# A change to a kernel

A Trainium2 kernel in raw Bass. Each change is traced through the code before it is run; then its result is given, and at the end why.

## The inputs

From the reference program:

~~~python
D_MODEL = 2048
BATCH = 1
SEQ = 256
DEPTH = 2
GRID_W = 64
CTX_LEN = 256
HD = 64
H_A = 8
D_A = H_A * HD
H_B = 12
HKV_B = 4
D_B = H_B * HD
KV_B = HKV_B * HD
H_C = 6
NOPE_C = 128
ROPE_DIM = 64
QK_C = NOPE_C + ROPE_DIM
V_C = 128
D_C = H_C * V_C
Q_LORA = 768
KV_LORA = 512
D_MIX = D_A + D_B + D_C
N_IN = 3 * D_A + D_B + 2 * KV_B + Q_LORA + KV_LORA + ROPE_DIM + D_MIX
NA_ROWS = 8
NA_COLS = 16
SW_WINDOW = 128
SW_BLOCK = 128
Q_BLOCK = 128
ROPE_BASE = 10000.0
ADA_SCALE = 0.5
EPS = 1e-6
NEG_INF = -1e30
DEPTH_2 = 1
N_META = 16
POOL_WIDTH = D_MODEL
POOL_WINDOWS = (2, 4, 8, 16)
N_POOL_GROUPS = len(POOL_WINDOWS)
POOL_GROUP = POOL_WIDTH // N_POOL_GROUPS
CONV_WIDTH = D_MODEL
CONV_K = 3
N_BRANCHES = 2
FFN_HIDDEN = ((8 * D_MODEL // 3 + 255) // 256) * 256
IN_PROJ_WIDTH = POOL_WIDTH + 3 * CONV_WIDTH + N_BRANCHES * D_MODEL
_drawn_inputs = setup_inputs
def setup_inputs(seed=0):
    out = dict(first_inputs(seed))
    for name, value in second_inputs(seed + 1).items():
        if name != "x":
            out[name + "_2"] = value
    return out
def setup_inputs(seed=0):
    import zlib
    import numpy as np
    out = dict(_drawn_inputs(seed))
    spreads = {}
    factors = {'norm_w': 8.0,
     'b_ada': 8.0,
     'qn_a': 8.0,
     'kn_a': 8.0,
     'rpb_a': 8.0,
     'qn_b': 8.0,
     'kn_b': 8.0,
     'sink_b': 8.0,
     'qa_norm': 8.0,
     'kva_norm': 8.0,
     'w_qb': 3.327,
     'qn_c': 8.0,
     'kn_c': 8.0,
     'norm_mix_g_2': 2.993,
     'b_gate_2': 8.0,
     'pool_scale_2': 47.021,
     'norm_ffn_g_2': 20.173,
     'norm_final_g_2': 7.772}
    for name, (base, spread) in spreads.items():
        noise = np.random.default_rng([zlib.crc32(name.encode()), seed]).standard_normal(out[name].shape)
        drawn = base * np.exp(spread * noise) if base else spread * noise
        out[name] = __import__('jax').numpy.asarray(drawn.astype(out[name].dtype))
    for name, factor in factors.items():
        out[name] = (out[name] * factor).astype(out[name].dtype)
    return out
~~~

## The kernel

This version passes the check below. Parts that the changes do not touch are left out, as marked.

~~~python
import concourse.bass as bass
import numpy as np
from concourse import mybir
F32 = mybir.dt.float32
F32R = mybir.dt.float32r
ALU = mybir.AluOpType
ACT = mybir.ActivationFunctionType
AXX = mybir.AxisListType.X
P = 128
D = 2048
DT = D // P
L = 256
DEPTH = 2
HD = 64
H_A, H_B, H_C = 8, 12, 6
# ... lines 16 to 18 left out
GRID_W, NA_COLS, NA_ROWS = 64, 16, 8
SW = 128
META = 16
N2 = META + L
FFN = 5632
FT = FFN // P
# ... lines 25 to 28 left out
CH = 1024
RAW = 4
RING = 3
# ... lines 32 to 43 left out
    at, out = 0, {}
# ... lines 45 to 56 left out
class Sig:
# ... lines 58 to 60 left out
    def up(self, *keys):
        self.n += self.step
        for k in keys:
            self.table[k if isinstance(k, tuple) else (k,)] = self.n
        return self.sem, self.step
    def at(self, *key):
        return self.sem, self.table[key] if Sig.known else 0
    def last(self):
        return self.sem, self.n
class Quiet:
    def then_inc(self, sem, step):
        return self
    def wait_ge(self, sem, n):
        return self
    def emit(self, *args, **kwargs):
        return self
    matmul = transpose = activation = tensor_tensor = tensor_scalar = scalar_tensor_tensor = emit
    tensor_copy = tensor_reduce = tensor_tensor_reduce = reciprocal = memset = dma_start = emit
class Group:
    def __init__(self, kind, layer, index, kt, width, cols, n, x, pieces, source, ready=None):
        self.kind, self.layer, self.index, self.kt, self.width, self.cols = kind, layer, index, kt, width, cols
        self.n, self.x, self.pieces, self.source, self.ready = n, x, pieces, source, ready
# ... lines 83 to 88 stand in the diff
def layer_groups(l):
    qa, ka, va = 0, 512, 1024
    qb, kb, vb = 1536, 2304, 2560
    cq, ckv, kpe, z = 2816, 3584, 4096, 4160
    nq = L if l else 2 * L
    tq, tk = nq // P, 4
# ... lines 95 to 100 left out
    for kind, cols, tt in (("ckv", cols_of(ckv, 512), tk), ("cq0", cols_of(cq, 512), tq),
                           ("cq1", cols_of(cq + 512, 256) + hb[8:], tq),
                           ("kvb", cols_of(kb, 256) + cols_of(vb, 256), tk), ("qb", hb[:8], tq),
                           ("ka", cols_of(ka, 512), tk), ("qa", cols_of(qa, 512), tq),
                           ("va", cols_of(va, 512), tk)):
# ... lines 106 to 116 left out
def tail_groups():
    def span(a):
        return [(a, a + 512)]
    mix, ffn = [], []
# ... lines 121 to 144 left out
        self.kind, self.tile = UNITS[unit]
# ... lines 146 to 161 left out
        self.queue, self.at, self.left = [], 0, {}
# ... lines 163 to 185 left out
        for g, after in zip(groups, groups[1:] + [None]):
# ... lines 187 to 221 left out
def make_plan():
# ... lines 223 to 225 left out
    mix, ffn = tail_groups()
# ... lines 227 to 290 left out
def build(nc, d):
# ... lines 292 to 298 left out
    a_ev, v_ev, p_ev, e_ev = sig("a_ev"), sig("v_ev"), sig("p_ev"), sig("e_ev")
# ... lines 300 to 314 left out
        at = place[0]
# ... lines 316 to 318 left out
    def sb(name, shape, dt, at):
        return nc.alloc_sbuf_tensor_at("sb_" + name, list(shape), dt, offset=at)
# ... lines 321 to 335 left out
    whi = own("whi", [P, RING, CH], F32R)
    whi_f = sb("whi_f", [P, RING, CH], F32, place[0] - 4 * RING * CH)
    wlo = own("wlo", [P, RING, CH], F32R)
    TB = 2048
    block = region(16 * TB * 2 + 32 * TB + 1024 + 12 * TB)
    HB = 16 * TB
    HH = sb("hi", [P, DT, 512], F32R, block)
    HL = sb("lo", [P, DT, 512], F32R, block + HB)
    HF = sb("hi_f", [P, DT, 512], F32, block)
    LF = sb("lo_f", [P, DT, 512], F32, block + HB)
    bias = [sb(f"bias{t}", [P, 9, 256], F32, block + HB + 3 * TB + t * 9 * 1024) for t in range(2)]
    t_at = block + 2 * HB
    T = sb("T", [P, 32, 512], F32, t_at)
    TR = sb("T_r", [P, 32, 512], F32R, t_at)
    VB = sb("vb", [P, 4, 256], F32, t_at + T_VB * TB)
    VA = sb("va", [P, 4, 512], F32, t_at + T_VA * TB)
    VC = sb("vc", [P, 4, 768], F32, block + 6 * TB)
    KP = sb("kp", [P, 4, HD], F32, t_at + 32 * TB)
    s_at = t_at + 32 * TB + 1024
    SC = sb("scr", [P, 12, 512], F32, s_at)
    SR = sb("scr_r", [P, 12, 512], F32R, s_at)
    PB = sb("p", [P, 2, 2, 512], F32, s_at)
    PT0 = sb("pt", [P, 2, 4, 256], F32, s_at + 4 * TB)
# ... lines 359 to 375 stand in the diff
    RES = sb("res", [P, DT, N2], F32, res_at)
    T2 = sb("tmp2", [P, 8, N2 + 16], F32, block + 3 * NB)
    T3 = sb("tmp3", [P, 4, N2], F32, t3_at)
    T4 = sb("tmp4", [P, 4, N2], F32, hn_at)
    SCALED = sb("scaled", [P, DT, L], F32, hn_at + 4 * N2 * 4)
    CV = sb("cv", [P, 4, N2 + 2], F32, block + 5 * NB)
    PS = nc.alloc_psum_tensor("ps", [P, 8, 512], F32)
# ... lines 383 to 385 left out
    def Pm(name, i, n=1):
        a = PARAM[name][0] + i
        return param[:, a:a + n]
# ... lines 389 to 413 left out
    def parts(g, k):
# ... lines 415 to 419 left out
            return ckv_parts(k)
        if g.x in ("hn", "latent"):
            a = 0 if g.kind == "ffn" else N2 - g.n
            return NH[:, k, a:a + g.n], NL[:, k, a:a + g.n]
        if g.x == "pooled":
# ... lines 425 to 430 stand in the diff
        return whi_f[:, idle_split[t.layer] % RING, 512 * h:512 * h + t.nk]
    idle_split = [next(g.m0 + LEAD for g in pl.groups if g.kind == "wout" and g.layer == l) for l in range(DEPTH)]
    def pt_of(t, h):
        if t.stream:
            return PTC[:, h, :, :]
        if t.layer and t.unit % 2:
            return T[:, T_QA:T_QA + 4, 256:512] if h else T[:, T_QB:T_QB + 4, 256:512]
        return PT0[:, h, :, :]
    def arow_of(g):
        return SC[:, 11, :] if g < ADA_FIRST else HF[:, 15, :]
    ada_opens = {8: 0, 20: 1}
    def ada_bank(g):
# ... lines 443 to 449 stand in the diff
                "kvb": (T_KB, Pm("kn_b", l))}
    heads_at = {"qa": (0, 8), "ka": (0, 8), "qb": (0, 8), "cq1": (256, 4), "kvb": (0, 4)}
    rope_kind = {"qb": 0, "cq1": 0, "kvb": 1}
    def squares_of(tag):
        if tag == "x":
# ... lines 455 to 457 left out
        if tag == 1:
            return T[:, 0, :], [T[:, 2, :], T[:, 3, :]], N2, 3, DT - 4
        if tag == "wo":
            return T2[:, 0, 0:N2], [T2[:, 2, 0:N2], T2[:, 3, 0:N2]], L, 3, DT - 4
# ... lines 462 to 468 left out
    def sync_engine(SP):
        SP.dma_start(param[:, :], d["param"]).then_inc(*param_in.up("in"))
        for n, what in enumerate(pl.loads):
            s = n % RAW
            if n >= RAW:
# ... lines 474 to 476 left out
                else:
                    SP.wait_ge(*lo.at(was[0].id, was[1]))
# ... lines 479 to 488 left out
    def tensor_engine(PE):
        def ada_chunk(g, c, n):
# ... lines 491 to 497 left out
            for j in range(2):
                k = 2 * c + j
                t = 32 * (k % 4)
                mm = PE.matmul(PS[t:t + 32, ada_bank(g), :], cond[:, k, :], raw[:, n % RAW, 512 * j:512 * j + 512],
                               start=k < 4, stop=k >= 12, tile_position=(0, t))
            mm.then_inc(*ada_used.up((g, c)))
        def ada_turn(g):
            PE.wait_ge(*a_ev.at("arow", g))
            for m in range(4):
                mm = PE.matmul(PS[:, ada_bank(g), 2 * m:2 * m + 2], arow_of(g)[:, m * P:(m + 1) * P], C("sum4"),
                               start=True, stop=True)
            mm.then_inc(*e_ev.up(("ada", g)))
        def mean(tag, buf, first, last, *keys):
            n, bank = squares_of(tag)[2:4]
            for t, a, w in token_tiles(n):
                mm = PE.matmul(PS[0:w, bank, t:t + 1], buf[:, a:a + w], C("mean"), start=first and t == 0, stop=last,
                               skip_group_check=True)
            mm.then_inc(*e_ev.up(*keys))
        def rstd_rows(tag):
            n, bank = squares_of(tag)[2:4]
            PE.wait_ge(*v_ev.at("recip", tag))
            for t, a, w in token_tiles(n):
                mm = PE.matmul(PS[:, bank, a:a + w], ssq[0:w, 0, t:t + 1].to_broadcast([w, P]), ident[0:w, 0:w],
                               start=True, stop=True)
            mm.then_inc(*e_ev.up(("rows", tag)))
        def ready(g, k):
# ... lines 524 to 533 left out
            elif g.ready == "pooled":
                PE.wait_ge(*v_ev.at("pooled", 4 * g.index + k))
            elif g.ready in ("conv", "mixed"):
                PE.wait_ge(*v_ev.at(g.ready, k))
            elif g.ready == "ffn":
                PE.wait_ge(*v_ev.at("ffn", k))
        def banks_left(g):
            for e in drains[g.kind]:
                PE.wait_ge(*{"a": a_ev, "v": v_ev, "p": p_ev}[e].at("free", g.id))
# ... lines 543 to 545 left out
        def chunk(g, c):
            m = g.m0 + c
            s = m % RING
            PE.wait_ge(*lo.at(g.id, c))
            if c == 0 and g.starts:
                banks_free(g)
            if c == 0 and g.kind == "wout" and g.index < 2:
                attention_left(g.layer, g.index)
            ks = range(c * g.kpc, min(g.kt, (c + 1) * g.kpc))
            for j, k in enumerate(ks):
                ready(g, k)
                if k == g.kt - 1 and g.after is not None:
# ... lines 558 to 564 stand in the diff
                        xt = slice(P * t, P * t + P)
                        PE.matmul(o, xh[:, xt], wh, start=k == 0, stop=False)
                        PE.matmul(o, xh[:, xt], wl, start=False, stop=False)
                        mm = PE.matmul(o, xl[:, xt], wh, start=False, stop=k == g.kt - 1)
                else:
                    for t in range(g.width // P):
                        o = PS[:, g.base + t, 0:g.n]
                        w = slice(w0 + t * P, w0 + t * P + P)
                        if g.kind == "kpe":
                            PE.matmul(o, whi[:, s, w], xh, start=k == 0, stop=False)
                            mm = PE.matmul(o, whi[:, s, w], xl, start=False, stop=k == g.kt - 1)
                            continue
                        PE.matmul(o, whi[:, s, w], xh, start=k == 0, stop=False)
                        PE.matmul(o, whi[:, s, w], xl, start=False, stop=False)
                        mm = PE.matmul(o, wlo[:, s, w], xh, start=False, stop=k == g.kt - 1)
            mm.then_inc(*used.up((g.id, c), *([("done", g.id)] if c == g.nch - 1 else [])))
        def evac(g, p):
            l = g.layer
            if g.kind == "kpe":
                if p == 0:
                    PE.wait_ge(*a_ev.at("kpt", l))
                    for t in range(4):
                        mm = PE.matmul(PS[:, g.base, t * P:t * P + HD], SC[:, 7, t * P:(t + 1) * P], C("fold"), start=True,
                                       stop=True)
                    mm.then_inc(*e_ev.up(("kpt", l)))
            elif g.kind in X_KINDS and g.kind != "va":
# ... lines 591 to 601 left out
                if g.kind in ("wqb", "wkvb"):
# ... lines 603 to 605 left out
                    mm = PE.transpose(PS[:, b, 2 * P:3 * P], r[:, 0:P], ident)
                else:
                    for i in range(2 if g.kind == "kvb" else 4):
                        mm = PE.transpose(PS[:, b, i * P:i * P + P], q[:, i * P:i * P + P], ident)
                mm.then_inc(*e_ev.up(("pb", *key)))
            elif g.kind in ("wout", "wo", "down"):
# ... lines 612 to 614 left out
                if k == npool:
                    PE.wait_ge(*p_ev.at("sq", tag, npool - 1))
                    PE.wait_ge(*v_ev.at("free", before_last(g).id))
# ... lines 618 to 623 left out
        def attention_left(l, half):
            slots = slots_of(l)
            last = len(slots) - 1
            if half == 0:
                PE.wait_ge(*maxed.at(l, last, 1))
            else:
                PE.wait_ge(*v_copied.at(l, last))
                PE.wait_ge(*a_copied.at(l, last))
                PE.wait_ge(*y_made.at(l, slots[last].unit, slots[last].stream))
                PE.wait_ge(*v_ev.at("ada", 19 if l == 0 else 23))
        def score(l, slots, s):
# ... lines 635 to 643 left out
            half = [slice(64 * h, 64 * h + 64) for h in range(2)]
# ... lines 645 to 658 left out
        def values(l, slots, s):
# ... lines 660 to 666 left out
            if t.kind == "C":
                for h in range(2):
                    a = P * (2 * t.tile + h)
                    for i, kt in enumerate(kts):
                        mm = PE.matmul(PS[:, O_BANK, 256 * h:256 * h + 256], VC[:, kt, a:a + P], pt_of(t, h)[:, i, :],
                                       start=i == 0, stop=i == len(kts) - 1)
            else:
                v, a = (VA, P * t.tile) if t.kind == "A" else (VB, P * (t.tile // 3))
                for i, kt in enumerate(kts):
                    for h in range(2):
                        o = PS[64 * h:64 * h + 64, O_BANK, 256 * t.stream:256 * t.stream + 256]
                        mm = PE.matmul(o, v[:, kt, a + 64 * h:a + 64 * h + 64], pt_of(t, h)[:, i, :], start=i == 0,
                                       stop=i == len(kts) - 1)
            mm.then_inc(*valued.up((l, t.unit, t.stream)))
        def att(l, slots, s):
            if s >= 4 and slots[s - 4].ends_stream:
                values(l, slots, s - 4)
            if 2 <= s < len(slots) + 2:
                t = slots[s - 2]
                for h in range(2):
# ... lines 687 to 689 left out
                    for kt in range(t.nk // P):
                        mm = PE.transpose(PS[:, 4 + h, kt * P:kt * P + P], p_of(t, h)[:, kt * P:kt * P + P], ident)
                    mm.then_inc(*turned.up((l, s - 2, h)))
# ... lines 693 to 724 left out
    O_BANK = 6
# ... lines 726 to 741 left out
    def scalar_engine(AC):
        def split(m):
# ... lines 744 to 750 left out
            if m >= RING:
                was = pl.splits[m - RING]
                AC.wait_ge(*used.at(was[0].id, was[1]))
            AC.activation(whi[:, s, 0:width], raw[:, r, 0:width], ACT.Copy).then_inc(*hi.up((g.id, c)))
        def ada_row(g):
# ... lines 756 to 758 left out
            AC.activation(arow_of(g), PS[:, ada_bank(g), :], ACT.Copy).then_inc(*a_ev.up(("arow", g)))
# ... lines 760 to 771 left out
        def root(tag):
# ... lines 773 to 776 left out
            if rest:
                ins = AC.activation(ssq[0:rest, 0, full:full + 1], PS[0:rest, bank, full:full + 1], ACT.Sqrt,
                                    bias=C("eps", rest))
            ins.then_inc(*a_ev.up(("root", tag)))
        def make_h(l, k):
# ... lines 782 to 785 left out
            for t in range(2):
                c = slice(256 * t, 256 * t + 256)
                ins = AC.activation(SC[:, 3 + i, c], SC[:, 1 + i, c], ACT.Identity, bias=ada[:, 48 * l + k, t:t + 1])
            ins.then_inc(*a_ev.up(("hb", l, k)))
            AC.wait_ge(*a_ev.last())
            if k == 0 and l:
                AC.wait_ge(*used.at("done", layer_last[l - 1].id))
            AC.activation(HH[:, k, :], SC[:, 3 + i, :], ACT.Copy).then_inc(*a_ev.up(("h", l, k)))
        def make_hn(tag, k):
# ... lines 795 to 800 stand in the diff
                AC.wait_ge(*used.at("done", gid))
            if g.kind == "z":
                i = 4 * g.index + p
                if g.index:
                    AC.wait_ge(*z_out[p].at(l, g.index - 1))
                AC.activation(SC[:, 8 + p, 0:g.n], PS[:, g.base + p, 0:g.n], ACT.Silu).then_inc(
                    *a_ev.up(("z", l, i), *([("free", gid)] if p == 3 else [])))
            elif g.kind == "kpe":
                kpe(g, p)
            elif g.kind == "va":
                if p < 4:
                    AC.activation(VA[:, p, :], PS[:, g.base + p, :], ACT.Copy).then_inc(
                        *a_ev.up(("va", l, p), *([("free", gid)] if p == 3 else [])))
            elif g.kind in X_KINDS:
# ... lines 815 to 822 left out
            elif g.kind == "u":
# ... lines 824 to 826 left out
                if k >= 2:
                    AC.wait_ge(*v_ev.at("pooled", k - 2))
                AC.activation(T2[:, 4 * (p % 2), 16 + N2 - g.n:16 + N2], PS[:, g.base + p, 0:g.n], ACT.Copy).then_inc(
                    *a_ev.up(("u", k), *([("free", gid)] if p == 3 else [])))
                AC.wait_ge(*v_ev.at("pool_sum", k))
                AC.activation(PH[:, k, 0:L], T2[:, 4 * (p % 2) + 3, 0:L], ACT.Copy).then_inc(*a_ev.up(("pooled", k)))
            elif g.kind == "gc":
                if g.index:
                    AC.wait_ge(*v_ev.at("conv_read", g.index - 1))
                for m in range(4):
                    ins = AC.activation(CV[:, m, META - 2:N2], PS[:, g.base + m, 0:g.n], ACT.Copy)
# ... lines 838 to 861 stand in the diff
                f = 2 * g.index + p
# ... lines 863 to 871 stand in the diff
            l = g.layer
            if p == 0:
                AC.activation(SC[:, 7, :], PS[:, g.base, :], ACT.Copy).then_inc(*a_ev.up(("kpt", l)))
                AC.wait_ge(*e_ev.at("kpt", l))
            t = p
            AC.activation(SC[:, 5, t * HD:(t + 1) * HD], PS[:, g.base, t * P:t * P + HD], ACT.Copy).then_inc(
                *a_ev.up(("kp", l, t)))
            AC.activation(SC[:, 5, 256 + t * HD:256 + (t + 1) * HD], PS[:, g.base, t * P:t * P + HD], ACT.Square,
                          accum_out=sk[:, t:t + 1]).then_inc(
                *a_ev.up(("sk", l, t), *([("free", g.id)] if t == 3 else [])))
        squared = {}
        def heads(g, p):
            l, nt = g.layer, g.n // P
            if p < nt:
# ... lines 886 to 899 left out
                elif g.kind == "kvb":
                    AC.activation(sq[:, 0:256], src[:, 0:256], ACT.Square).then_inc(*a_ev.up(("sqh", *key)))
                    AC.activation(VB[:, t, :], src[:, 256:512], ACT.Copy).then_inc(*a_ev.up(("read", *key)))
# ... lines 903 to 905 left out
                elif g.kind == "wkvb":
# ... lines 907 to 910 left out
                    AC.activation(VC[:, t, 2 * P * g.index:2 * P * g.index + 2 * P].rearrange("p (h c) -> p h c", c=P),
                                  v[:, :, P:256], ACT.Copy, scale=rq[:, t, 2:3]).then_inc(*a_ev.up(("read", *key)))
                else:
                    AC.activation(sq, src, ACT.Square).then_inc(*a_ev.up(("sqh", *key), ("read", *key)))
                if g.kind not in ("ckv", "cq0"):
# ... lines 916 to 919 left out
                    AC.activation(ssq[:, j, 0:n], ssq[:, j, 0:n], ACT.Sqrt, bias=C("eps"), scale=1.0 / d_).then_inc(
                        *a_ev.up(("root", *key)))
            t = p - 2
            if t >= 0:
# ... lines 924 to 927 left out
                free = [("free", g.id)] if t == nt - 1 else []
# ... lines 929 to 957 left out
                ins.then_inc(*a_ev.up(("pa", *key), *free))
        def latent_roots(l):
            AC.wait_ge(*v_ev.at("rq_sum", l))
            AC.activation(rq[:, :, 0], rq[:, :, 0], ACT.Sqrt, bias=C("eps"), scale=1.0 / Q_LORA)
            AC.activation(rq[:, :, 2], rq[:, :, 2], ACT.Sqrt, bias=C("eps"), scale=1.0 / KV_LORA).then_inc(
                *a_ev.up(("rq_root", l)))
        def make_cq(l, k):
# ... lines 965 to 967 left out
            if k == 2:
                AC.wait_ge(*used.at("done", first_last[l].id))
            AC.activation(cq_parts(k)[0][:, 0:n], T[:, T_CQ + k, 0:n], ACT.Copy, scale=Pm("qa_norm", 6 * l + k)).then_inc(
                *a_ev.up(("cq", l, k)))
        def make_kv(l, k):
            AC.activation(ckv_parts(k)[0], T[:, T_CKV + k, :], ACT.Copy, scale=Pm("kva_norm", 4 * l + k)).then_inc(
                *a_ev.up(("ckv", l, k)))
        def make_y(l, j):
# ... lines 976 to 981 left out
            AC.activation(HH[:, j, 0:n], y_rows(y)[:, 0:n], ACT.Copy).then_inc(*a_ev.up(("y_hi", l, j)))
# ... lines 983 to 993 left out
        def att(l, slots, s):
            if 2 <= s < len(slots) + 2:
# ... lines 996 to 1000 left out
                AC.activation(pt_of(t, 1)[:, :, P * t.qt:P * t.qt + P],
                              PS[:, 5, 0:t.nk].rearrange("p (a b) -> p a b", b=P), ACT.Copy).then_inc(
                    *a_copied.up((l, s - 2)))
        for st in pl.steps:
            if st[0] == "start":
# ... lines 1006 to 1008 left out
                AC.activation(cond[:, :, 0:2], param[:, a0:a0 + 2 * DT].rearrange("p (a b) -> p a b", b=2),
                              ACT.Silu).then_inc(*a_ev.up(("cond",)))
# ... lines 1011 to 1061 left out
    def vector_engine(VE):
        def mine(ins, *keys):
            return ins.then_inc(*v_ev.up(*keys))
        def split(m):
# ... lines 1066 to 1068 left out
            VE.wait_ge(*hi.at(g.id, c))
            if g.kind == "kpe":
                v = whi[:, s, 0:width].rearrange("p (a b) -> p a b", b=P)[:, :, HD:P]
                w_ = raw[:, r, 0:width].rearrange("p (a b) -> p a b", b=P)[:, :, HD:P]
                VE.tensor_tensor(v, w_, v.bitcast(F32), ALU.subtract).then_inc(*lo.up((g.id, c)))
                return
            VE.tensor_tensor(wlo[:, s, 0:width], raw[:, r, 0:width], whi[:, s, 0:width].bitcast(F32),
                             ALU.subtract).then_inc(*lo.up((g.id, c)))
# ... lines 1077 to 1085 left out
        def rstd(tag, dst):
# ... lines 1087 to 1094 left out
            VE.tensor_copy(dst[:, 0:n], PS[:, bank, 0:n]).then_inc(*v_ev.up(("rstd", tag)))
            VE.wait_ge(*v_ev.last())
# ... lines 1097 to 1103 left out
        def scaled(l, k):
            if k >= 2:
                VE.wait_ge(*a_ev.at("hb", l, k - 2))
            for t in range(2):
                c = slice(256 * t, 256 * t + 256)
# ... lines 1109 to 1111 left out
        def make_h(l, k):
            if k == 0:
                scaled(l, 0)
            if k + 1 < DT:
                scaled(l, k + 1)
            VE.wait_ge(*a_ev.at("h", l, k))
            VE.tensor_tensor(HL[:, k, :], SC[:, 3 + k % 2, :], HH[:, k, :].bitcast(F32), ALU.subtract).then_inc(
# ... lines 1119 to 1124 stand in the diff
                VE.wait_ge(*v_ev.at(tag, k - 2))
            VE.scalar_tensor_tensor(T2[:, 4 + k % 2, 0:n], RES[:, k, N2 - n:], Pm(wname, k), T2[:, 1, 0:n], ALU.mult,
                                    ALU.mult).then_inc(*v_ev.up(("xs", tag, k)))
        def make_hn(tag, k):
            n = N2 if tag == "hn_mix" else L
            if k == 0:
# ... lines 1131 to 1134 left out
            VE.tensor_tensor(NL[:, k, 0:n], T2[:, 4 + k % 2, 0:n], NH[:, k, 0:n].bitcast(F32),
                             ALU.subtract).then_inc(*v_ev.up((tag, k)))
        def evac(g, p):
            l, gid = g.layer, g.id
            if p == 0:
                VE.wait_ge(*used.at("done", gid))
            if g.kind in X_KINDS and g.kind != "va":
                heads(g, p)
            elif g.kind == "wout":
                k = 4 * g.index + p
                if k in (0, 6, 12):
                    VE.wait_ge(*xo_in[k].at(l))
                for t in range(1 if l else 2):
                    c = slice(256 * t, 256 * t + 256)
                    o = RES[:, k, META:] if l else T[:, k, c]
                    ins = VE.scalar_tensor_tensor(o, PS[:, g.base + p, c], ada[:, 48 * l + 2 * DT + k, t:t + 1],
                                                  T[:, 16 + k, c], ALU.mult, ALU.add)
# ... lines 1152 to 1158 stand in the diff
                    scaled_out(k)
            elif g.kind == "u":
                k, w_ = 4 * g.index + p, WINDOWS[g.index]
                base = 4 * (p % 2)
                if k == 0:
                    VE.wait_ge(*v_ev.at("hn_mix", DT - 1))
# ... lines 1165 to 1168 left out
                src, step = base, 1
                while step < w_:
                    dst = base + 1 + (src - base) % 2
                    a, b = 16 + N2 - g.n + 2 * step - 1, 16 + N2
                    VE.tensor_tensor(T2[:, dst, a:b], T2[:, src, a:b], T2[:, src, a - step:b - step], ALU.add).then_inc(
                        *v_ev.up())
                    VE.wait_ge(*v_ev.last())
                    src, step = dst, step * 2
                VE.scalar_tensor_tensor(T2[:, base + 3, 0:L], T2[:, src, 16 + META:16 + N2], 1.0 / w_,
                                        T2[:, base, 16 + META:16 + N2], ALU.mult, ALU.subtract).then_inc(
                    *v_ev.up(("pool_sum", k)))
                VE.wait_ge(*a_ev.at("pooled", k))
                VE.tensor_tensor(PL[:, k, 0:L], T2[:, base + 3, 0:L], PH[:, k, 0:L].bitcast(F32), ALU.subtract).then_inc(
                    *v_ev.up(("pooled", k)))
# ... lines 1183 to 1189 stand in the diff
                for m in range(4):
                    o = CV[:, m, META - 2:N2]
                    ins = VE.tensor_tensor(o, o, PS[:, g.base + m, 0:g.n], ALU.mult)
                ins.then_inc(*v_ev.up(("cv", g.index), ("free", gid)))
            elif g.kind == "gb":
                k = 4 * g.index + p
                Y = T3[:, p % 2, 0:L]
                VE.wait_ge(*v_ev.at("cv", g.index))
                if k >= 2:
                    VE.wait_ge(*v_ev.at("conv", k - 2))
                VE.tensor_scalar(Y, CV[:, p, META - 2:N2 - 2], Pm("conv_w", k), None, ALU.mult).then_inc(*v_ev.up())
                for tap in (1, 2):
# ... lines 1202 to 1218 stand in the diff
                if p == 0:
# ... lines 1220 to 1226 stand in the diff
                VE.wait_ge(*a_ev.at("mixed", k))
                VE.tensor_tensor(PL[:, k, 0:L], Y, PH[:, k, 0:L].bitcast(F32), ALU.subtract).then_inc(
                    *v_ev.up(("mixed", k)))
# ... lines 1230 to 1240 stand in the diff
            l, nt = g.layer, g.n // P
            if p < nt:
                t = p
                key = (g.id, t)
                sq, q, r = SC[:, t % 2, :], SC[:, 2 + t % 3, :], SC[:, 5 + t % 2, :]
                src = PS[:, g.base + t, :]
                j = 1 + (g.id * 4 + t) % 6
                lat = t < 2
                if t >= 3:
                    VE.wait_ge(*e_ev.at("pb", g.id, t - 3))
                if t >= 2 and g.kind == "wqb":
                    VE.wait_ge(*e_ev.at("pb", g.id, t - 2))
# ... lines 1253 to 1255 left out
                elif g.kind in heads_at:
# ... lines 1257 to 1264 left out
                    VE.wait_ge(*v_ev.last())
# ... lines 1266 to 1269 left out
                    if g.kind in rope_kind and lat:
# ... lines 1271 to 1273 left out
                        VE.wait_ge(*v_ev.last())
                        VE.tensor_tensor(q3, q3, r[:, 0:n * HD].rearrange("p (h c) -> p h c", c=HD), ALU.add).then_inc(
                            *v_ev.up(("made", *key)))
                else:
                    VE.wait_ge(*a_ev.at("sqh", *key))
                    if g.kind == "wqb":
# ... lines 1280 to 1283 left out
                        VE.wait_ge(*v_ev.last())
# ... lines 1285 to 1288 left out
                        VE.wait_ge(*v_ev.last())
                        VE.tensor_scalar(ssq[:, j, 2:4], ssq[:, j, 0:2], rq[:, t, 0:1], None, ALU.mult).then_inc(
                            *v_ev.up())
                        VE.wait_ge(*v_ev.last())
# ... lines 1293 to 1295 left out
                        if lat:
# ... lines 1297 to 1302 left out
                            VE.wait_ge(*v_ev.last())
# ... lines 1304 to 1310 left out
                    else:
                        VE.tensor_reduce(ssq[:, j, 0:2], sq[:, 0:256].rearrange("p (h c) -> p h c", c=P), AXX,
                                         ALU.add).then_inc(*v_ev.up())
                        VE.wait_ge(*v_ev.last())
# ... lines 1315 to 1318 left out
                        VE.wait_ge(*v_ev.last())
                        VE.tensor_scalar(ssq[:, j, 2:4], ssq[:, j, 0:2], rq[:, t, 2:3], None, ALU.mult).then_inc(
                            *v_ev.up())
                        VE.wait_ge(*v_ev.last())
# ... lines 1323 to 1327 left out
            if t >= 0:
                key = (g.id, t)
                free = [("free", g.id)] if t == nt - 1 else []
                if g.kind in ("wqb", "wkvb"):
# ... lines 1332 to 1336 left out
                    ins.then_inc(*v_ev.up(("pv", *key), *free))
                elif free:
                    v_ev.table["free", g.id] = v_ev.n
        def latent_norms(l):
# ... lines 1341 to 1344 left out
            VE.wait_ge(*v_ev.last())
            VE.tensor_tensor(rq[:, :, 1], rq[:, :, 0], rq[:, :, 0], ALU.mult).then_inc(*v_ev.up())
            VE.tensor_tensor(rq[:, :, 3], rq[:, :, 2], rq[:, :, 2], ALU.mult).then_inc(*v_ev.up())
            VE.wait_ge(*v_ev.last())
# ... lines 1349 to 1366 left out
        def score(l, slots, s):
            t = slots[s]
            for h in range(2):
# ... lines 1370 to 1372 left out
                if t.kind == "A" and t.tile == 0 and t.stream == 0 and h == 0:
                    VE.wait_ge(*p_ev.at("bias", l, t.qt))
# ... lines 1375 to 1378 left out
        def att(l, slots, s):
            if 1 <= s <= len(slots):
# ... lines 1381 to 1383 left out
                if t.kind == "B":
                    VE.tensor_tensor(st_[:, 1, :], st_[:, 1, :], st_[:, 3, :], ALU.add).then_inc(*v_ev.up())
                    VE.wait_ge(*v_ev.last())
                VE.reciprocal(st_[:, 2, :], st_[:, 1, :]).then_inc(*v_ev.up())
                VE.wait_ge(*v_ev.last())
# ... lines 1389 to 1411 left out
        for st in pl.steps:
            if st[0] == "start":
# ... lines 1414 to 1420 left out
                VE.wait_ge(*v_ev.last())
# ... lines 1422 to 1454 left out
            elif st[0] == "final":
                VE.wait_ge(*v_ev.at("x", "down", DT - 1))
                for k in range(DT - 4, DT):
                    scaled_out(k)
                VE.wait_ge(*v_ev.last())
# ... lines 1460 to 1468 left out
    def pool_engine(PO):
        def square(tag, k):
            acc, bufs, n, _, npool = squares_of(tag)
            if 1 <= k < npool:
                PO.wait_ge(*a_ev.at("sq", tag, k))
                if k > 1:
                    PO.wait_ge(*p_ev.last())
# ... lines 1476 to 1478 left out
        def make_rope(l):
# ... lines 1480 to 1483 left out
            PO.wait_ge(*p_ev.last())
# ... lines 1485 to 1487 left out
            PO.wait_ge(*p_ev.last())
        def swap(dst, src, n, kind, t, *keys):
            w_ = rope[:, kind, 1, t * HD:(t + 1) * HD].rearrange("p (b c) -> p b c", c=32)
            PO.wait_ge(*p_ev.last())
# ... lines 1492 to 1496 left out
            ins.then_inc(*p_ev.up(*keys))
        def heads(g, p):
# ... lines 1499 to 1513 left out
            elif g.kind == "wkvb":
                j = 1 + (g.id * 4 + t) % 6
                PO.wait_ge(*v_ev.at("rs", *key))
                if t >= 2:
                    PO.wait_ge(*e_ev.at("pb", g.id, t - 2))
# ... lines 1519 to 1522 left out
        def kpe(g, t):
# ... lines 1524 to 1526 left out
            if t >= 2:
                PO.tensor_copy(KP[:, t, :], src).then_inc(*p_ev.up(("kp", l, t), *([("free", g.id)] if t == 3 else [])))
# ... lines 1529 to 1532 left out
            PO.wait_ge(*p_ev.last())
# ... lines 1534 to 1542 left out
        def load_bias(l, t):
            PO.dma_start(bias[t][:, 0:8, :].rearrange("p a b -> p (a b)"), d["bias"][l, t]).then_inc(*bias_in[t].up(l))
            PO.memset(bias[t][:, 8, :], 0.0).then_inc(*p_ev.up())
# ... lines 1546 to 1550 left out
        for st in pl.steps:
# ... lines 1552 to 1588 left out
            elif st[0] == "attended":
                l, slots = st[1:]
                last = slots[-1]
                PO.wait_ge(*valued.at(l, last.unit, last.stream))
# ... lines 1593 to 1599 left out
                else:
                    PO.wait_ge(*y_made.at(l, last.unit, last.stream))
                    PO.dma_start(RES[:, :, 0:META], d["meta"]).then_inc(*meta_in.up("in"))
# ... lines 1603 to 1653 left out
def pack(inputs):
# ... lines 1655 to 1660 left out
    for n, what in enumerate(loads):
# ... lines 1662 to 1674 left out
        dst = stream[n, :, :nk * width].reshape(P, nk, width)
        at = 0
# ... lines 1677 to 1709 left out
    bias = np.zeros((DEPTH, 2, 2, GRID_W, H_A, 4, GRID_W), np.float32)
    for t in range(2):
        for half in range(2):
# ... lines 1713 to 1716 left out
    bias = bias.reshape(DEPTH, 2, P, H_A * 256)
# ... lines 1718 to 1739 left out
~~~

## The check

Each version is built for the chip and then run in the instruction-level simulator with its race detector on. The run must end, and the outputs must be finite and agree with the reference within bounds. A version can fail by a data race, a semaphore race, a deadlock, NaN or inf, wrong values, a read of memory that it has not written, or a refusal by the build. The simulator fills memory that was never written with NaN and refuses most reads of bytes that still belong to an earlier tile.

## Change 1, to the kernel above

~~~diff
--- before.py
+++ after.py
@@ -83,6 +83,7 @@
         self.kpc = CH // width
         self.nch = -(-kt // self.kpc)
         self.base = self.before = self.after = self.id = None
+PAIRED = ("ya", "gb", "ga", "gbr", "mix", "wo", "ffn", "down")
 X_KINDS = ("ckv", "cq0", "cq1", "kvb", "qb", "ka", "qa", "va", "wqb", "wkvb")
 def cols_of(a, n, step=HD):
     return [(c, c + step) for c in range(a, a + n, step)]
@@ -359,17 +360,17 @@
     PTC = sb("ptc", [P, 2, 2, 256], F32, s_at + 8 * TB)
     ZB = sb("zb", [P, 2, 512], F32, s_at + 10 * TB)
     NB = DT * N2 * 4
-    PH = sb("pooled_hi", [P, DT, N2], F32R, block)
-    PL = sb("pooled_lo", [P, DT, N2], F32R, block + NB)
-    CHI = sb("conv_hi", [P, DT, N2], F32R, block + 2 * NB)
-    CLO = sb("conv_lo", [P, DT, N2], F32R, block + 3 * NB)
+    PX = sb("pooled", [P, 2, DT, N2], F32R, block)
+    PH, PL = PX[:, 0, :, :], PX[:, 1, :, :]
+    CX = sb("conv", [P, 2, DT, N2], F32R, block + 2 * NB)
+    CHI, CLO = CX[:, 0, :, :], CX[:, 1, :, :]
     YA = sb("ya", [P, DT, N2], F32, block + 4 * NB)
     G4 = sb("g4", [P, 4, N2], F32, block + 5 * NB)
-    FH = sb("ffn_hi", [P, FT, N2], F32R, block)
-    FL = sb("ffn_lo", [P, FT, N2], F32R, block + FT * N2 * 4)
+    FX = sb("ffn", [P, 2, FT, N2], F32R, block)
+    FH, FL = FX[:, 0, :, :], FX[:, 1, :, :]
     hn_at = block + 2 * FT * N2 * 4
-    NH = sb("hn_hi", [P, DT, N2], F32R, hn_at)
-    NL = sb("hn_lo", [P, DT, N2], F32R, hn_at + NB)
+    NX = sb("hn", [P, 2, DT, N2], F32R, hn_at)
+    NH, NL = NX[:, 0, :, :], NX[:, 1, :, :]
     t3_at = hn_at + 2 * NB
     res_at = block + 153600 - NB
     assert t3_at + 4 * N2 * 4 <= res_at and block + 5 * NB + 4 * (N2 + 2) * 4 <= hn_at
@@ -425,6 +426,12 @@
             return PH[:, 4 * g.index + k, 0:g.n], PL[:, 4 * g.index + k, 0:g.n]
         a, b = {"conv": (CHI, CLO), "mixed": (PH, PL), "ffn": (FH, FL)}[g.x]
         return a[:, k, 0:g.n], b[:, k, 0:g.n]
+    def both_parts(g, k):
+        if g.x == "pooled":
+            k += 4 * g.index
+        v = {"hn": NX, "latent": NX, "pooled": PX, "mixed": PX, "conv": CX, "ffn": FX}[g.x]
+        a = META if g.x == "latent" else 0
+        return v[:, :, k, a:a + L]
     def p_of(t, h):
         if t.s % 3 < 2:
             return PB[:, t.s % 3, h, 0:t.nk]
@@ -443,7 +450,7 @@
         return 6 + g % 2 if g < ADA_FIRST else 7
     drains = {"z": "a", "kpe": "a", "ckv": "av", "cq0": "av", "cq1": "av", "kvb": "av", "qb": "av", "ka": "av",
               "qa": "av", "va": "a", "wqb": "av", "wkvb": "av", "wout": "v", "u": "a", "gc": "a", "ya": "v", "v": "v",
-              "gb": "v", "ga": "a", "gbr": "a", "mix": "v", "wo": "v", "ffn": "av", "down": "v"}
+              "gb": "v", "ga": "v", "gbr": "v", "mix": "v", "wo": "v", "ffn": "v", "down": "v"}
     def norm_tiles(l):
         return {"qa": (T_QA, wq[:, 4 * l:4 * l + 1]), "ka": (T_KA, Pm("kn_a", l)),
                 "qb": (T_QB, wq[:, 4 * l + 1:4 * l + 2]), "cq1": (T_QB + 4, wq[:, 4 * l + 1:4 * l + 2]),
@@ -558,7 +565,13 @@
                     banks_free(g.after)
                 w0 = j * g.width
                 xh, xl = parts(g, k)
-                if g.kind in X_KINDS:
+                if g.kind in PAIRED:
+                    both = both_parts(g, k)
+                    for t in range(4):
+                        w = slice(w0 + t * P, w0 + t * P + P)
+                        PE.matmul(PS[:, g.base + t, :], whi[:, s, w], both, start=k == 0, stop=False)
+                        mm = PE.matmul(PS[:, g.base + t, 0:L], wlo[:, s, w], xh, start=False, stop=k == g.kt - 1)
+                elif g.kind in X_KINDS:
                     wh, wl = whi[:, s, w0:w0 + g.width], wlo[:, s, w0:w0 + g.width]
                     for t in range(g.n // P):
                         o = PS[:, g.base + t, 0:g.width]
@@ -795,6 +808,8 @@
             n = N2 if tag == "hn_mix" else L
             AC.wait_ge(*v_ev.at("xs", tag, k))
             AC.activation(NH[:, k, 0:n], T2[:, 4 + k % 2, 0:n], ACT.Copy).then_inc(*a_ev.up((tag, k)))
+        def half(dst, g, p):
+            AC.activation(dst, PS[:, g.base + p, L:], ACT.Copy).then_inc(*a_ev.up(("half", g.id, p)))
         def evac(g, p):
             l, gid = g.layer, g.id
             if p == 0:
@@ -838,24 +853,32 @@
                 ins.then_inc(*a_ev.up(("gc", g.index), ("free", gid)))
             elif g.kind == "gb":
                 k = 4 * g.index + p
+                if k >= 2:
+                    AC.wait_ge(*v_ev.at("conv_y", k - 2))
+                half(T3[:, 2 + p % 2, 0:L], g, p)
                 AC.wait_ge(*v_ev.at("conv_y", k))
                 AC.activation(CHI[:, k, 0:L], T3[:, p % 2, 0:L], ACT.Copy).then_inc(*a_ev.up(("conv", k)))
             elif g.kind == "ga":
                 k = 4 * g.index + p
-                if k >= 2:
-                    AC.wait_ge(*v_ev.at("gated", k - 2))
-                AC.activation(T3[:, 2 + p % 2, 0:L], PS[:, g.base + p, 0:L], ACT.Sigmoid,
-                              bias=Pm("b_gate", k)).then_inc(
-                    *a_ev.up(("ga", k), *([("free", gid)] if p == 3 else [])))
+                AC.wait_ge(*(v_ev.at("gated", k - 2) if k >= 2 else v_ev.at("conv_y", DT - 2 + k)))
+                half(T3[:, 2 + p % 2, 0:L], g, p)
+                AC.wait_ge(*v_ev.at("ga_sum", k))
+                AC.activation(T3[:, 2 + p % 2, 0:L], T3[:, 2 + p % 2, 0:L], ACT.Sigmoid, bias=Pm("b_gate", k)).then_inc(
+                    *a_ev.up(("ga", k)))
             elif g.kind == "gbr":
                 if g.index:
                     AC.wait_ge(*v_ev.at("mix_read", g.index - 1))
                 for m in range(4):
-                    ins = AC.activation(G4[:, m, 0:L], PS[:, g.base + m, 0:L], ACT.Sigmoid,
+                    half(G4[:, m, 0:L], g, m)
+                AC.wait_ge(*v_ev.at("gbr_sum", g.index))
+                for m in range(4):
+                    ins = AC.activation(G4[:, m, 0:L], G4[:, m, 0:L], ACT.Sigmoid,
                                         bias=Pm("b_gate", DT + 4 * g.index + m))
-                ins.then_inc(*a_ev.up(("gbr", g.index), ("free", gid)))
+                ins.then_inc(*a_ev.up(("gbr", g.index)))
             elif g.kind == "mix":
                 k = 4 * g.index + p
+                AC.wait_ge(*(v_ev.at("mixed", k - 2) if k >= 2 else v_ev.at("conv", DT - 2 + k)))
+                half(T3[:, p % 2, 0:L], g, p)
                 AC.wait_ge(*v_ev.at("mix_y", k))
                 AC.activation(PH[:, k, 0:L], T3[:, p % 2, 0:L], ACT.Copy).then_inc(*a_ev.up(("mixed", k)))
             elif g.kind == "ffn":
@@ -863,9 +886,11 @@
                 if f == 0:
                     AC.wait_ge(*v_ev.at("hn_ffn", DT - 1))
                 if f >= 2:
-                    AC.wait_ge(*v_ev.at("ffn_y", f - 2))
-                AC.activation(T3[:, 2 + p, 0:L], PS[:, g.base + p, 0:L], ACT.Silu).then_inc(
-                    *a_ev.up(("silu", f), *([("free", gid)] if p == 1 else [])))
+                    AC.wait_ge(*v_ev.at("ffn", f - 2))
+                half(T3[:, 2 + p, 0:L], g, p)
+                half(T3[:, p, 0:L], g, 2 + p)
+                AC.wait_ge(*v_ev.at("gate", f))
+                AC.activation(T3[:, 2 + p, 0:L], T3[:, 2 + p, 0:L], ACT.Silu).then_inc(*a_ev.up(("silu", f)))
                 AC.wait_ge(*v_ev.at("ffn_y", f))
                 AC.activation(FH[:, f, 0:L], T3[:, p, 0:L], ACT.Copy).then_inc(*a_ev.up(("ffn", f)))
         def kpe(g, p):
@@ -1119,6 +1144,9 @@
                 *v_ev.up(("h", l, k)))
         def scaled_out(k):
             VE.tensor_scalar(SCALED[:, k, :], RES[:, k, META:], Pm("norm_final", k), None, ALU.mult).then_inc(*v_ev.up())
+        def both_sums(dst, g, p, *keys):
+            VE.wait_ge(*a_ev.at("half", g.id, p))
+            VE.tensor_tensor(dst, dst, PS[:, g.base + p, 0:L], ALU.add).then_inc(*v_ev.up(*keys))
         def scaled_hn(tag, k):
             n, wname = (N2, "norm_mix") if tag == "hn_mix" else (L, "norm_ffn")
             if k >= 2:
@@ -1152,7 +1180,9 @@
                 ins.then_inc(*v_ev.up(("x", l, k), *([("free", gid)] if p == 3 else [])))
             elif g.kind in ("wo", "down"):
                 k = 4 * g.index + p
-                VE.tensor_tensor(RES[:, k, META:], RES[:, k, META:], PS[:, g.base + p, 0:L], ALU.add).then_inc(
+                VE.tensor_tensor(RES[:, k, META:], RES[:, k, META:], PS[:, g.base + p, 0:L], ALU.add).then_inc(*v_ev.up())
+                VE.wait_ge(*v_ev.last())
+                VE.tensor_tensor(RES[:, k, META:], RES[:, k, META:], PS[:, g.base + p, L:], ALU.add).then_inc(
                     *v_ev.up(("x", g.kind, k), *([("free", gid)] if p == 3 else [])))
                 if g.kind == "down" and k < DT - 4:
                     VE.wait_ge(*v_ev.last())
@@ -1183,7 +1213,13 @@
             elif g.kind == "ya":
                 for m in range(4):
                     k = 4 * g.index + m
-                    ins = VE.tensor_scalar(YA[:, k, 0:L], PS[:, g.base + m, 0:L], Pm("pool_scale", k), None, ALU.mult)
+                    VE.tensor_scalar(YA[:, k, 0:L], PS[:, g.base + m, 0:L], Pm("pool_scale", k), None, ALU.mult).then_inc(
+                        *v_ev.up())
+                VE.wait_ge(*v_ev.last())
+                for m in range(4):
+                    k = 4 * g.index + m
+                    ins = VE.scalar_tensor_tensor(YA[:, k, 0:L], PS[:, g.base + m, L:], Pm("pool_scale", k), YA[:, k, 0:L],
+                                                  ALU.mult, ALU.add)
                 ins.then_inc(*v_ev.up(("ya", g.index), ("free", gid)))
             elif g.kind == "v":
                 VE.wait_ge(*a_ev.at("gc", g.index))
@@ -1202,17 +1238,26 @@
                     VE.wait_ge(*v_ev.last())
                     VE.scalar_tensor_tensor(Y, CV[:, p, META - 2 + tap:N2 - 2 + tap], Pm("conv_w", DT * tap + k), Y,
                                             ALU.mult, ALU.add).then_inc(*v_ev.up())
+                both_sums(T3[:, 2 + p % 2, 0:L], g, p)
                 VE.wait_ge(*v_ev.last())
-                VE.tensor_tensor(Y, Y, PS[:, g.base + p, 0:L], ALU.mult).then_inc(
+                VE.tensor_tensor(Y, Y, T3[:, 2 + p % 2, 0:L], ALU.mult).then_inc(
                     *v_ev.up(("conv_y", k), *([("free", gid), ("conv_read", g.index)] if p == 3 else [])))
                 VE.wait_ge(*a_ev.at("conv", k))
                 VE.tensor_tensor(CLO[:, k, 0:L], Y, CHI[:, k, 0:L].bitcast(F32), ALU.subtract).then_inc(
                     *v_ev.up(("conv", k)))
             elif g.kind == "ga":
                 k = 4 * g.index + p
+                if k >= 2:
+                    VE.wait_ge(*v_ev.at("gated", k - 2))
+                both_sums(T3[:, 2 + p % 2, 0:L], g, p, ("ga_sum", k), *([("free", gid)] if p == 3 else []))
                 VE.wait_ge(*a_ev.at("ga", k))
                 VE.tensor_tensor(YA[:, k, 0:L], YA[:, k, 0:L], T3[:, 2 + p % 2, 0:L], ALU.mult).then_inc(
                     *v_ev.up(("gated", k)))
+            elif g.kind == "gbr":
+                if g.index:
+                    VE.wait_ge(*v_ev.at("mix_read", g.index - 1))
+                for m in range(4):
+                    both_sums(G4[:, m, 0:L], g, m, *([("gbr_sum", g.index), ("free", gid)] if m == 3 else []))
             elif g.kind == "mix":
                 k = 4 * g.index + p
                 Y = T3[:, p % 2, 0:L]
@@ -1220,7 +1265,9 @@
                     VE.wait_ge(*a_ev.at("gbr", g.index))
                 if k >= 2:
                     VE.wait_ge(*v_ev.at("mixed", k - 2))
-                VE.tensor_tensor(Y, PS[:, g.base + p, 0:L], G4[:, p, 0:L], ALU.mult).then_inc(
+                both_sums(Y, g, p)
+                VE.wait_ge(*v_ev.last())
+                VE.tensor_tensor(Y, Y, G4[:, p, 0:L], ALU.mult).then_inc(
                     *v_ev.up(*([("free", gid), ("mix_read", g.index)] if p == 3 else [])))
                 VE.wait_ge(*v_ev.last())
                 VE.tensor_tensor(Y, Y, YA[:, k, 0:L], ALU.add).then_inc(*v_ev.up(("mix_y", k)))
@@ -1230,11 +1277,13 @@
             elif g.kind == "ffn":
                 f = 2 * g.index + p
                 Y = T3[:, p, 0:L]
-                VE.wait_ge(*a_ev.at("silu", f))
                 if f >= 2:
                     VE.wait_ge(*v_ev.at("ffn", f - 2))
-                VE.tensor_tensor(Y, T3[:, 2 + p, 0:L], PS[:, g.base + 2 + p, 0:L], ALU.mult).then_inc(
-                    *v_ev.up(("ffn_y", f), *([("free", gid)] if p == 1 else [])))
+                both_sums(T3[:, 2 + p, 0:L], g, p, ("gate", f))
+                both_sums(Y, g, 2 + p, *([("free", gid)] if p == 1 else []))
+                VE.wait_ge(*a_ev.at("silu", f))
+                VE.wait_ge(*v_ev.last())
+                VE.tensor_tensor(Y, T3[:, 2 + p, 0:L], Y, ALU.mult).then_inc(*v_ev.up(("ffn_y", f)))
                 VE.wait_ge(*a_ev.at("ffn", f))
                 VE.tensor_tensor(FL[:, f, 0:L], Y, FH[:, f, 0:L].bitcast(F32), ALU.subtract).then_inc(*v_ev.up(("ffn", f)))
         def heads(g, p):
~~~

### Trace

1. The hunks, in order.
- `PAIRED` names ya, gb, ga, gbr, mix, wo, ffn, down.
- PH/PL, CHI/CLO, FH/FL, NH/NL become halves of 4-D tensors PX, CX, FX, NX at the same offsets.
- `both_parts` returns `v[:, :, k, a:a + L]`, shape [128, 2, 256].
- `drains`: ga, gbr and ffn become "v".
- `chunk`: two matmuls per bank, N=512 with `whi`, N=256 with `wlo`.
- ScalarE: `half` copies `PS[:, g.base + p, L:]` to T3 or G4 and raises ("half", id, p); it is used in gb, ga, gbr, mix, ffn.
- VectorE: `both_sums` adds `PS[:, g.base + p, 0:L]`; wo, down and ya read both halves; a new gbr branch; new keys ga_sum, gbr_sum, gate.

2. Do bytes move? NB = 16·272·4 = 17408, so `PX[:, 1]` starts at block + NB, as PL did. `FX[:, 1]` starts at 44·272·4 = 47872, as FL did. No space is added.

3. Is the matmul legal and the sum right? The moving operand has dim 0 on partitions, then a step of 4352 elements (11968 for FX) inside the row, which fits 16 bits; 2·256 = 512 columns fill one bank. At k=0 `start=True` clears the bank's bits and writes all 512 columns, so the `wlo` matmul adds onto 0:256. Columns 0:256 end as whi·xh + wlo·xh, 256:512 as whi·xl. The two matmuls of one bank cover different column ranges and only the narrower carries `stop`. The Trainium skill ("PSUM — Partial Sum Buffer") states that the last-matmul flag has no observable effect on hardware; whether the builder or simulator checks group extents, the Trainium skill does not say. This stays open.

4. Do `both` and `xh` name the same columns? For "latent", `parts` gives a = N2 − g.n = 16 = META when n = 256. For "hn", `parts` gives a = 0 for kind ffn, which matches. The x of ga and gbr is set in `tail_groups`, which is left out; a non-ffn "hn" group with n = 256 would mismatch. The old evacuations read `0:L` for L latent tokens, which fits "latent".

5. Bank collisions. In `both_sums`, `VE.wait_ge(*a_ev.at("half", g.id, p))` precedes VectorE's read of the same bank, and the increment sits on the activation. ScalarE's next `half` reads another bank. In wo, down and ya only VectorE reads. No two engines meet on a bank.

6. Freeing. With drains "v", TensorE waits on v ("free", gid). gb, ga, gbr, mix: free is raised at p=3 or m=3, at or after a `both_sums` that waited on half 3, and a_ev counts in order, so halves 0 to 2 are covered. ffn: free at p=1 follows the wait on half 3, ScalarE's last bank read. The new gbr branch needs `used.at("done", gid)`, which VectorE's `evac` has at p == 0; ("half", id, m) also implies it. The step loop that dispatches VectorE's `evac` for gbr, and how often, is left out.

7. gb, T3 slots 2 and 3. k=0: ScalarE writes T3[2] with no wait of its own. Earlier T3 users? t3_at = block + 95744 + 34816 = 130560, up to 134912. This lies in the `SC` range (s_at = block + 132096), KP and T of the attention layers, finished through the data chain to `hn_mix`; u uses T2 at 52224 to 61440, v uses CV. On VectorE, `both_sums` at k writes T3[2+k%2] after half k, which waited on conv_y k−2, and `VE.wait_ge(*v_ev.last())` then covers both the add and the last tap before `Y·T3`.

8. ga. k=0 waits on ("conv_y", 14), slot 2 (p=2); k=1 on conv_y 15, slot 3. This presumes all gb precede ga 0; the kinds' listing suggests it, the plan lines are left out. k≥2 waits on ("gated", k−2), the last reader. Chain: half → ga_sum → Sigmoid in place → ("ga", k) → gated. ScalarE's Sigmoid k−2 write precedes half k through gated k−2. No cycle: ga_sum needs only half k, issued before ScalarE's wait. If gb(i) and ga(i) were interleaved, k=0 would deadlock on conv_y 14.

9. That question deserves a test. CV sits at block + 5·NB, the same as G4, and the old gbr at index 0 had no wait on `conv_read`; CLO at 3·NB overlaps T2, used by u. The old ga also wrote only slots 2 and 3, so it gives no evidence on gb/ga order. The old mix wrote Y = T3[p%2] with no conv wait for k<2, and mix groups need x = "conv" complete over all 16 k, so every gb precedes mix 0. For ga: `("gated", k)` multiplies YA and needs ya only. G4 aliasing CV forces gbr 0 after gb 3, and ga is listed beside gbr. The printed lines favour gb finishing first but do not prove it.

10. gbr. ScalarE waits on `mix_read` of index−1 before overwriting G4; for index 0 the done wait alone applies, as the old Sigmoid write had. ("gbr_sum") is raised on the m=3 add; VectorE's queue is strict FIFO and the counter includes m=0..2, each of which also increments. Sigmoid then follows, and mix waits on ("gbr", index).

11. mix. ScalarE now writes T3[p%2]. k=0 waits on ("conv", 14), the CLO subtract reading T3[0]; k=1 on conv 15. k≥2 waits on ("mixed", k−2), the PL subtract, which itself waited on ScalarE's own read of that slot. `v_ev.last()` separates add, multiply and add. The free key moved with the multiply, after the PSUM read.

12. ffn. f=0: T3[2], T3[0] written after ("hn_ffn", 15), which follows all of mix through wo. f=2: ("ffn", 0) covers FL's read of T3[0], follows ffn_y 0 (read of T3[2]) and a ("ffn", 0). Keys: p=0 raises halves 0 and 2, p=1 halves 1 and 3; VectorE waits on exactly these. ScalarE issues both halves before waiting on gate; VectorE raises gate before waiting on silu. f=43 (index 21, p=1) waits on ffn 41.

13. wo, down, ya. Each second pass follows `VE.wait_ge(*v_ev.last())`; each instruction has one PSUM tensor input; (a·s) + (b·s) gives the scaled sum. Every write of PH, CHI, FH, NH columns read by `both` is covered by `ready`, whose v keys mark the lo write after the hi write.

14. Weighing. No printed line yields a certain fault. Open points, all possible only: the group extent in step 3, VectorE's gbr dispatch, and the gb/ga order. The riskiest new access is ScalarE's write of T3[p%2] in mix at k<2, closed by `v_ev.at("conv", DT - 2 + k)`. The forecast is a pass.

Verdict before the run: it passes the check (chance of passing: 66 in 100).

### Result

The version passed the check. It also gave the right result on a Trainium2 chip.

## Why change 1 passed

A near version read memory that it had not written, or went out of bounds:

~~~text
RuntimeError: Attempt to read data for sbuf tensor sb_pooled_x_100 (id: 57) accessed memory that's potentially conflicting with
  - sb_pooled_hi_83 (line 321, 
~~~

From that version to this one:

~~~diff
--- before.py
+++ after.py
@@ -361,15 +361,15 @@
     ZB = sb("zb", [P, 2, 512], F32, s_at + 10 * TB)
     NB = DT * N2 * 4
-    PH = sb("pooled_hi", [P, DT, N2], F32R, block)
-    PL = sb("pooled_lo", [P, DT, N2], F32R, block + NB)
-    CHI = sb("conv_hi", [P, DT, N2], F32R, block + 2 * NB)
-    CLO = sb("conv_lo", [P, DT, N2], F32R, block + 3 * NB)
+    PX = sb("pooled", [P, 2, DT, N2], F32R, block)
+    PH, PL = PX[:, 0, :, :], PX[:, 1, :, :]
+    CX = sb("conv", [P, 2, DT, N2], F32R, block + 2 * NB)
+    CHI, CLO = CX[:, 0, :, :], CX[:, 1, :, :]
     YA = sb("ya", [P, DT, N2], F32, block + 4 * NB)
     G4 = sb("g4", [P, 4, N2], F32, block + 5 * NB)
-    FH = sb("ffn_hi", [P, FT, N2], F32R, block)
-    FL = sb("ffn_lo", [P, FT, N2], F32R, block + FT * N2 * 4)
+    FX = sb("ffn", [P, 2, FT, N2], F32R, block)
+    FH, FL = FX[:, 0, :, :], FX[:, 1, :, :]
     hn_at = block + 2 * FT * N2 * 4
-    NH = sb("hn_hi", [P, DT, N2], F32R, hn_at)
-    NL = sb("hn_lo", [P, DT, N2], F32R, hn_at + NB)
+    NX = sb("hn", [P, 2, DT, N2], F32R, hn_at)
+    NH, NL = NX[:, 0, :, :], NX[:, 1, :, :]
     t3_at = hn_at + 2 * NB
     res_at = block + 153600 - NB
@@ -427,8 +427,4 @@
         a, b = {"conv": (CHI, CLO), "mixed": (PH, PL), "ffn": (FH, FL)}[g.x]
         return a[:, k, 0:g.n], b[:, k, 0:g.n]
-    NX = sb("hn_x", [P, 2, DT, N2], F32R, hn_at)
-    PX = sb("pooled_x", [P, 2, DT, N2], F32R, block)
-    CX = sb("conv_x", [P, 2, DT, N2], F32R, block + 2 * NB)
-    FX = sb("ffn_x", [P, 2, FT, N2], F32R, block)
     def both_parts(g, k):
         if g.x == "pooled":
~~~

The easiest break was the new paired matmul operand, `v[:, :, k, a:a + L]` from `both_parts`, which reads the hi and lo halves through one 4-D tensor. The line `PH, PL = PX[:, 0, :, :], PX[:, 1, :, :]` keeps it right. ScalarE's copy into `PH[:, k, 0:L]` and VectorE's subtract into `PL[:, k, 0:L]` then write tensor `sb_pooled`, the same tensor that the matmul reads. The other three pairs are built alike.

The near version kept `pooled_hi` and `pooled_lo` as separate tensors and laid `pooled_x` over the same bytes. Nothing wrote under that name, so the read of `sb_pooled_x_100` was refused as conflicting with `sb_pooled_hi_83`. The reader is likely the ya matmul; the message names tensors only. The rule comes from the check and the message: the simulator refuses most reads that do not use the tensor that last wrote those bytes. Offsets were equal in both versions (block and block + 17408), so the alias likely held the right bytes; on a chip, not run.

The other new hazards, ScalarE's `half` writes into T3 and G4 and its bank reads, are closed by the waits on ("done", gid), `conv_y`, `gated`, `conv`, `mixed`, `hn_ffn`, `ffn`, `mix_read`, and by the ("half", id, p) wait in `both_sums`.

The trace in hindsight. Steps 5 to 12 decided the forecast by closing each `half` write and bank read. Steps 1 and 2 recorded the halves as slices of PX, CX, FX, NX but checked offsets only; the tensor name under which the bytes are written, which the near version broke, was not raised as a risk. Step 3 left the group extent open; steps 4, 6, 8 and 9, and step 13 for the `ready` wait on NH and NL, rested on left-out lines. The result settles them: the paired accumulation group of step 3 is accepted, `both` and `xh` cover the same columns, VectorE's gbr branch is dispatched, and the gb/ga order gives no deadlock.

To carry over. When a change reads existing SBUF buffers through a new, wider view in a kernel that places tensors by hand, check that the writers write through that same tensor, as slices of it; equal offsets alone do not satisfy the simulator's ownership check.
